# A change to a kernel

A Trainium2 kernel in raw Bass. Each change is traced through the code before it is run; then its result is given, and at the end why.

## The inputs

From the reference program:

~~~python
D_MODEL = 1024
BATCH = 1
SEQ = 256
DEPTH = 2
N_MEM = 256
EPS = 1e-6
NEG = -1e30
NSA_HEAD_DIM = 64
NSA_HEADS = (D_MODEL // 2) // NSA_HEAD_DIM
NSA_KV_GROUPS = 2
NSA_Q_WIDTH = NSA_HEADS * NSA_HEAD_DIM
NSA_KV_WIDTH = NSA_KV_GROUPS * NSA_HEAD_DIM
L_CMP = 32
D_CMP = 16
CMP_HIDDEN = 2 * NSA_HEAD_DIM
L_SLC = 64
N_SLC_SEL = 16
WINDOW = 512
Q_BLOCK = 128
FORCE_BONUS = 1.0e3
SGU_WIDTH = D_MODEL // 4
SGU_GROUPS = 4
SGU_CHUNK = 128
POOL_WIDTH = D_MODEL // 4
POOL_WINDOWS = (2, 4, 8, 16)
N_BRANCH = 3
IN_SPLITS = (NSA_Q_WIDTH, 6 * NSA_KV_WIDTH, 3 * NSA_HEADS, 2 * SGU_WIDTH, POOL_WIDTH, N_BRANCH * D_MODEL)
IN_WIDTH = NSA_Q_WIDTH + 6 * NSA_KV_WIDTH + 3 * NSA_HEADS + 2 * SGU_WIDTH + POOL_WIDTH + N_BRANCH * D_MODEL
XA_HEADS = 4
XA_HEAD_DIM = 128
XA_WIDTH = XA_HEADS * XA_HEAD_DIM
PEER_HEADS = 8
PEER_KEYS = 128
PEER_EXPERTS = PEER_KEYS * PEER_KEYS
PEER_QDIM = 128
PEER_TOPK = 16
PEER_BLOCK = 128
kernel_name = "hybrid_nsa_sgu_pool_peer_block"
~~~

The reference program's inputs, by name, type and shape:

~~~text
x: float32 [1, 256, 1024]
mem: float32 [1, 256, 1024]
mix_norm: float32 [2, 1024]
w_in: float32 [2, 1024, 5144]
nsa_q_norm: float32 [2, 64]
nsa_k_norm: float32 [2, 3, 64]
cmp_pe: float32 [2, 2, 32, 64]
cmp_w1: float32 [2, 2, 32, 64, 128]
cmp_w2: float32 [2, 2, 128, 64]
sgu_ln_g: float32 [2, 256]
sgu_ln_b: float32 [2, 256]
sgu_w: float32 [2, 4, 128, 128]
sgu_b: float32 [2, 4, 128]
pool_w: float32 [2, 4, 64, 64]
pool_scale: float32 [2, 256]
lift_a: float32 [2, 512, 1024]
lift_b: float32 [2, 256, 1024]
lift_c: float32 [2, 256, 1024]
w_out: float32 [2, 1024, 1024]
xa_norm: float32 [2, 1024]
mem_norm: float32 [2, 1024]
xa_wq: float32 [2, 1024, 512]
xa_wk: float32 [2, 1024, 512]
xa_wv: float32 [2, 1024, 512]
xa_q_norm: float32 [2, 128]
xa_k_norm: float32 [2, 128]
xa_wo: float32 [2, 512, 1024]
ffn_norm: float32 [2, 1024]
peer_wq: float32 [2, 1024, 1024]
peer_keys1: float32 [2, 128, 64]
peer_keys2: float32 [2, 128, 64]
peer_u: float32 [2, 16384, 1024]
peer_v: float32 [2, 16384, 1024]
~~~

## The kernel

This version passes the check below. Parts that the changes do not touch are left out, as marked.

~~~python
from contextlib import ExitStack
import numpy as np
import concourse.bass as bass
from concourse import mybir
F32 = mybir.dt.float32
F32R = mybir.dt.float32r
BF16 = mybir.dt.bfloat16
U32 = mybir.dt.uint32
ALU = mybir.AluOpType
ACT = mybir.ActivationFunctionType
AX = mybir.AxisListType
P = 128
DEPTH, D, S, MEM = 2, 1024, 256, 256
EPS, NEG = 1e-6, -1e30
HEADS, DK, KVG = 8, 64, 2
# ... lines 16 to 19 left out
SGU_W, SGU_G, POOL_W = 256, 4, 256
# ... lines 21 to 23 left out
T = S // P
KD = D // P
COL = 512
# ... lines 27 to 42 left out
ORDER = [(b, k) for b in BLOCKS for k in range(pieces_of(b))]
# ... lines 44 to 50 left out
ORDER[_at:_at + KD] = [(f"xo{n}", k) for n, k in ((0, 0), (1, 0), (0, 1), (1, 1), (0, 2), (0, 3), (1, 2), (1, 3))]
# ... lines 52 to 55 left out
LAST = {b: i + 1 for i, (b, _) in enumerate(ORDER)}
FIRST = {b: i for i, (b, _) in reversed(list(enumerate(ORDER)))}
XQ_DONE = (ORDER.index(("xq", 3)) + 1, LAST["xq"])
# ... lines 59 to 65 stand in the diff
GROUP = 4
UNITS = [(t, g, q) for g in range(KVG) for t in range(T) for q in range(GROUP)]
USES += [("s0", 0), ("s1", 1)]
for _u in range(len(UNITS)):
    USES += [(f"p_T{_u}", 2)]
    if _u + 2 < len(UNITS):
        USES += [(f"s{_u + 2}", _u % 2)]
# ... lines 73 to 83 stand in the diff
G_STEPS = S // G_TOK
HALF = KEYS // 2
# ... lines 86 to 97 left out
C_MIX, C_XA, C_FFN, C_MEM = 0, 8, 16, 24
C_QN, C_KN, C_XQN, C_XKN, C_PSC, C_SB, C_END = 32, 33, 36, 37, 38, 40, 44
# ... lines 100 to 126 left out
def trunk(nc, x, mem, stream, cols, parb, parr, lnrow, zgw, consts, pm, tril, out):
    ctx = ExitStack()
    with ctx:
# ... lines 130 to 136 left out
        X = sb("X", [P, T, D])
        h_rows = sb("h_rows", [P, KD, 2, S], F32R)
        h_hi, h_lo = h_rows[:, :, 0, :], h_rows[:, :, 1, :]
# ... lines 140 to 142 left out
        col = sb("col", [P, C_END])
# ... lines 144 to 159 left out
        memx, xn, junk = (region(n, T * D, T, D) for n in ("memx", "xn", "junk"))
        mk, mv, zq, sg, ot, tmp = (region(n, T * 512, T, 512) for n in ("mk", "mv", "zq", "sg", "o", "tmp"))
# ... lines 162 to 184 left out
        ob, vn = (region(n, T * SGU_W, T, SGU_W) for n in ("ob", "vn"))
        dT = region("dT", 512, 2, S)
        yT = region("yT", 512, 2, S)
# ... lines 188 to 195 left out
        merged = region("merged", T * D, T, D)
# ... lines 197 to 211 left out
        def rows_of(tag, kt):
            return (h2_hi, h2_lo) if tag in SECOND and kt < KD // 2 else (h_hi, h_lo)
# ... lines 214 to 256 left out
        acc = ctx.enter_context(nc.psum_tensor("acc", [P, 4, COL], F32))
# ... lines 258 to 273 left out
        PER = dict(
            layer_free=2, half_free=1,
# ... lines 276 to 282 stand in the diff
            sgw_ready=1, ln_mean=1, ln_sqrt=1, vn_ready=1, ob_ready=1,
# ... lines 284 to 296 left out
        turn, seen = {}, [0] * 4
# ... lines 298 to 310 left out
        def bank(name):
            return aux[:, turn[name][0], :]
        class Engine:
# ... lines 314 to 317 left out
            def wait(self, name, k=None):
                s = sig[name]
                self.e.wait_ge(s.sem, self.value(s, s.per if k is None else k))
# ... lines 321 to 323 left out
            def wait_drained(self, use):
                b, j = turn[use]
                self.e.wait_ge(drained[b].sem, self.value(drained[b], j + 1))
# ... lines 327 to 333 left out
            def wait_pieces(self, n):
                self.e.wait_ge(used, self.layer * PIECES + (SLOTS + n))
            def settle(self):
                self.e.sem_inc(settled, 1)
            def step(self, ins, name=None, drains=None, block=None):
                if drains is not None:
                    b, j = turn[drains]
                    ins.then_inc(drained[b].sem, 1)
                    drained[b].sent += 1
                    self.wait_drained(drains)
                elif block is not None:
                    s = sig[f"acc_free{PARITY[block]}"]
                    ins.then_inc(s.sem, 1)
                    s.sent += 1
                    self.wait_block(block)
                elif name is not None:
                    s = sig[name]
                    ins.then_inc(s.sem, 1)
                    s.sent += 1
                    self.e.wait_ge(s.sem, self.value(s, s.sent))
                else:
                    self.n += 1
                    ins.then_inc(self.own, 1)
                    self.e.wait_ge(self.own, self.n)
# ... lines 358 to 368 left out
        def _(sp):
# ... lines 370 to 384 left out
            for t in range(T):
                for i, dh in enumerate((1, 0)):
                    sp.wait_ge(rows_final, 2 * t + i + 1)
                    cs = slice(dh * COL, (dh + 1) * COL)
                    sp.dma_start(out[t * P:(t + 1) * P, cs], X[:, t, cs]).then_inc(out_done, 16)
            sp.wait_ge(out_done, 2 * T * 16)
        @block.gpsimd
        def _(pool):
            pool.sem_inc(lo_ready, HELD)
            for layer in range(DEPTH):
                for first, end in ((0, SHARED), (SHARED, PIECES)):
                    with pool.Fori(0, (end - first) // HELD) as i:
                        for k in range(HELD):
# ... lines 398 to 404 left out
                            nc.gpsimd.tensor_tensor(w_lo[:, k % SLOTS, :], raw[:, k // PER_CHUNK, k % PER_CHUNK, :],
                                                    w_hi[:, k % SLOTS, :].bitcast(F32), ALU.subtract).then_inc(lo_ready, 1)
        @block.scalar
        def _(act):
            def load_memory(a, at):
                act.dma_start(memx, mem.rearrange("(t p) d -> p t d", p=P)).then_inc(sig["mem_in"].sem, 16)
                act.dma_start(col[:], cols[at].rearrange("o p c -> p (o c)")).then_inc(sig["mem_in"].sem, 16)
            def memory_hi(a, i):
                a.wait_filled(f"mem_T{i}")
                src = bank(f"mem_T{i}").rearrange("p (k t) -> p k t", t=S)
                for k in range(2):
                    kt = 2 * i + k
                    a.step(nc.scalar.activation(h_hi[:, kt, :], src[:, k, :], ACT.Copy,
                                                scale=col[:, C_MEM + kt:C_MEM + kt + 1]), "mem_hi" if k else None)
# ... lines 419 to 422 left out
            act.dma_start(col[:], cols[0:1].rearrange("o p c -> p (o c)")).then_inc(mem_first, 16)
# ... lines 424 to 426 left out
            def hi_piece(k, turn_value, free_value):
                act.wait_ge(chunk_in[(k // PER_CHUNK) % RAW], turn_value)
                act.wait_ge(used, free_value)
                nc.scalar.activation(w_hi[:, k % SLOTS, :], raw[:, (k // PER_CHUNK) % RAW, k % PER_CHUNK, :],
                                     ACT.Copy).then_inc(hi_ready, 1)
            hi_piece(0, 16, 1)
            first.wait_filled("mem_T0")
            act.dma_start(X[:], x.rearrange("(t p) d -> p t d", p=P)).then_inc(x_in, 16)
# ... lines 435 to 444 left out
            for layer in range(DEPTH):
# ... lines 446 to 451 left out
                def hi(n, late=False):
                    for _ in range(n):
                        k = done[0]
                        hi_piece(k, layer * TURNS + (k // PER_TURN + 1) * 16, layer * PIECES + (k + 1))
                        done[0] += 1
                        for m in range(5):
                            if done[0] == LAST[f"z_m{m}"] + SLOTS:
                                due.append(m)
                                if not late:
                                    read_gates(due.pop())
                def read_gates(m):
                    b = f"z_m{m}"
                    a.wait_pieces(LAST[b])
# ... lines 465 to 477 stand in the diff
                                                    accum_out=xsq[:, 2 * n + t:2 * n + t + 1]),
# ... lines 479 to 492 left out
                for name, size, src in (("zgw", 256, zgw), ("w1", 4256, parb), ("sgw", 896, parr)):
                    act.dma_start(big[:, OFF[name]:OFF[name] + size],
                                  src[bass.ds(layer, 1)].rearrange("o p c -> p (o c)")).then_inc(params, 16)
# ... lines 496 to 499 left out
                act.dma_start(region("tril", 256), tril).then_inc(params, 16)
# ... lines 501 to 514 stand in the diff
                root(ssh, "qk_mean", "qk_sqrt")
                hi(5)
# ... lines 517 to 521 left out
                a.step(nc.scalar.activation(zg_parts, bank("zg_p")[:, 0:S], ACT.Copy), drains="zg_p")
# ... lines 523 to 529 left out
                a.step(nc.scalar.activation(hid_parts, bank("hid_p")[:, 0:CMP_HID], ACT.Copy), drains="hid_p")
                a.wait_filled("hid")
                a.step(nc.scalar.activation(hidT[:, :, :, 0:N_CMP], bank("hid")[:, 0:64].rearrange(
                    "p (c g n) -> p c g n", c=2, g=2)[:, :, :, 0:N_CMP], ACT.Gelu_apprx_tanh), drains="hid")
                a.wait_filled("zg")
                a.step(nc.scalar.activation(ng, bank("zg")[:, 0:48].rearrange("p (t c) -> p t c", t=T), ACT.Tanh,
                                            scale=0.5),
                       drains="zg")
# ... lines 538 to 542 left out
                for u, (t, g, q) in enumerate(UNITS):
                    w = P * (t + 1)
                    a.wait("s_ready", u + 1)
                    for br in range(2):
                        at = GROUP * br + q
                        a.step(nc.scalar.activation(sring[:, u % 2, br, 0:w], sring[:, u % 2, br, 0:w], ACT.Exp,
                                                    bias=nmx[:, u % 2, br:br + 1],
                                                    accum_out=sums[:, (u // GROUP) % 2, at:at + 1]),
                               "p_exp" if br == 1 else None)
                    if due:
                        read_gates(due.pop())
                    if u == 0:
                        a.wait("cs_ready")
# ... lines 556 to 579 stand in the diff
                    half_squares(n)
# ... lines 581 to 588 left out
                def x_exps(u):
                    a.wait("xs_ready", u + 1)
                    for t in range(T):
                        rows = bank(f"xs{u}")[:, t * MEM:(t + 1) * MEM]
# ... lines 593 to 595 left out
                def x_probs(u):
                    use = f"xp_T{u}"
                    a.wait_filled(use)
                    a.step(nc.scalar.activation(xpT[:, u], bank(use).rearrange("p (n s) -> p n s", n=4), ACT.Copy), drains=use)
# ... lines 600 to 607 left out
                x_exps(0)
                x_square(1)
# ... lines 610 to 628 stand in the diff
                    half_squares(n)
                    hi((3, 2)[n])
# ... lines 631 to 643 stand in the diff
                    at = slice(key, key + 1) if isinstance(i, int) else bass.ds(i * 4 + key, 1)
                    return experts[:, at, :].rearrange("p o t -> p (o t)")
                def key_out(i, key):
                    if in_halves(key):
                        per_body = 4 if key >= HALF else len(SUMMED)
                        act.wait_ge(sig["u_sum"].sem, layer * SUMS + i * per_body + sums_before(key + 1))
                        rows = key_rows(i, key)
                    else:
                        act.wait_ge(used, layer * PIECES + i * 8 + (PROJ + SLOTS + 2 * (key + 1)))
                        rows = acc[:, key % 4, 0:S]
                    nc.scalar.activation(key_rows(i, key), rows, ACT.Gelu_apprx_tanh).then_inc(sig["u_out"].sem, 1)
                def key_hi(i, key):
                    if key >= 2:
                        act.wait_ge(used, layer * PIECES + i * 8 + (SLOTS + PROJ + U_PIECES + 2 * (key - 1)))
                    nc.scalar.activation(eg[:, key % 2, 0, :], key_rows(i, key), ACT.Copy).then_inc(sig["eg_hi"].sem, 1)
# ... lines 659 to 734 left out
        def _(pe_):
# ... lines 736 to 741 left out
            def memory_T(e, i, start=False):
                if not start or i >= 2:
                    e.wait("mem_in")
                e.wait_bank_free(f"mem_T{i}")
# ... lines 746 to 756 left out
            for layer in range(DEPTH):
# ... lines 758 to 761 left out
                def fill(ins, use):
                    b, _ = turn[use]
                    ins.then_inc(filled[b].sem, 1)
                    filled[b].sent += 1
                def transposes(use, sources, waited=False):
                    if not waited:
                        e.wait_bank_free(use)
                    at = 0
                    for src in sources:
                        rows = src.shape[0]
# ... lines 772 to 791 stand in the diff
                        wk = slice(h * P, (h + 1) * P)
                        pe_.matmul(dst, w_hi[:, slot, wk], r_hi, start=first and h % 2 == 0, stop=False, skip_group_check=True)
                        pe_.matmul(dst, w_hi[:, slot, wk], r_lo, start=False, stop=False, skip_group_check=True)
                        ins = pe_.matmul(dst, w_lo[:, slot, wk], r_hi, start=False, stop=last, skip_group_check=True)
                    return ins
                def x_query_piece(at, slot, k0, first, last):
                    for i in range(2):
                        r_hi, r_lo = h_hi[:, k0 + i, :], h_lo[:, k0 + i, :]
                        for h in range(2):
                            dst = acc[:, at, h * S:(h + 1) * S]
# ... lines 802 to 806 left out
                def take(n):
                    for _ in range(n):
                        b, k = ORDER[done[0]]
                        first, last = done[0] == FIRST[b], done[0] == LAST[b] - 1
                        if first:
                            i = BLOCKS.index(b)
                            s = sig[f"acc_free{PARITY[b]}"]
                            pe_.wait_ge(s.sem, s.value(layer, i // 2))
                        pe_.wait_ge(lo_ready, layer * PIECES + (HELD + done[0] + 1))
                        slot = done[0] % SLOTS
# ... lines 817 to 822 stand in the diff
                        elif tag == "fu":
                            ins = query_piece(PARITY[b] * 2, slot, r_hi[:, kt, :], r_lo[:, kt, :], first, last)
                        for t in range(T if tag not in ("fu", "xa") else 0):
                            dst = acc[:, PARITY[b] * 2 + t, :]
                            ts = slice(t * P, (t + 1) * P)
                            pe_.matmul(dst, r_hi[:, kt, ts], w_hi[:, slot, :], start=first, stop=False)
                            pe_.matmul(dst, r_hi[:, kt, ts], w_lo[:, slot, :], start=False, stop=False)
                            ins = pe_.matmul(dst, r_lo[:, kt, ts], w_hi[:, slot, :], start=False, stop=last)
                        ins.then_inc(used, 1)
                        done[0] += 1
                for n in range(T):
                    if n == 0:
                        e.wait("half_free", 0)
                    else:
# ... lines 837 to 844 stand in the diff
                take(8)
# ... lines 846 to 848 left out
                take(8)
# ... lines 850 to 867 left out
                e.wait("q_twice")
# ... lines 869 to 949 left out
                for t in range(T):
                    for h in range(8):
# ... lines 952 to 955 left out
                        if t == T - 1 and h >= 6:
# ... lines 957 to 963 stand in the diff
                    if u + 2 < len(UNITS):
                        scores(u + 2)
                    take(1)
# ... lines 967 to 970 left out
                    for br in range(2):
# ... lines 972 to 980 left out
                    if u in (2, 3):
                        e.wait_drained("pc_T")
                        e.wait_drained("cmp_v")
                        e.wait_bank_free(f"oc{u - 2}")
# ... lines 985 to 999 stand in the diff
                    for t in range(T):
# ... lines 1001 to 1035 left out
                take(1)
                xvalues(1)
                take(3)
                xprobs(2)
                xprobs(3)
                xvalues(2)
                xvalues(3)
# ... lines 1043 to 1053 stand in the diff
                    dst = acc[:, q % 4, 0:S]
                    pe_.matmul(dst, wh, h_hi[:, kt, :], start=(kt == 0), stop=False)
                    pe_.matmul(dst, wh, h_lo[:, kt, :], start=False, stop=False)
                    return pe_.matmul(dst, w_lo[:, r % SLOTS, wk * P:(wk + 1) * P], h_hi[:, kt, :],
                                      start=False, stop=(kt == KD - 1))
                def key_both(r, kt):
                    q, wk = r // 2, kt % 4
# ... lines 1061 to 1068 left out
                def first_keys(k0, n=2):
                    for r in range(2 * k0, 2 * (k0 + n)):
# ... lines 1071 to 1073 left out
                        for k in range(4):
                            kt = (r % 2) * 4 + k
# ... lines 1076 to 1080 left out
                e.wait_block("pq1")
# ... lines 1082 to 1127 left out
                def value_piece(i, k0, r, start=False, stop=False):
# ... lines 1129 to 1133 left out
                    for t in range(T):
                        ts = slice(t * P, (t + 1) * P)
                        dst = acc[:, 2 * dh + t, :]
# ... lines 1137 to 1158 left out
                def last_pieces():
                    pe_.wait_ge(sig["eg_ready"].sem, layer * KEYS + KEYS)
                    pe_.wait_ge(lo_ready, layer * PIECES + (HELD + PROJ + U_PIECES + 2 * KEYS))
                    for t in range(T):
                        ts = slice(t * P, (t + 1) * P)
                        for dh, slot in ((1, 6 % SLOTS), (0, 7 % SLOTS)):
                            dst = acc[:, 2 * dh + t, :]
# ... lines 1166 to 1175 left out
        def _(dve):
# ... lines 1177 to 1184 left out
            def memory_lo(d, i):
                d.wait("mem_hi", i + 1)
                src = bank(f"mem_T{i}").rearrange("p (k t) -> p k t", t=S)
                for k in range(2):
                    kt = 2 * i + k
                    ins = V.scalar_tensor_tensor(out=h_lo[:, kt, :], in0=src[:, k, :], scalar=col[:, C_MEM + kt:C_MEM + kt + 1],
                                                 in1=h_hi[:, kt, :].bitcast(F32), op0=ALU.mult, op1=ALU.subtract)
                    if k:
                        d.step(ins, drains=f"mem_T{i}")
# ... lines 1194 to 1214 left out
            for layer in range(DEPTH):
                marks = counts()
                d = Engine(dve, layer, dve_step)
# ... lines 1218 to 1239 stand in the diff
                    for t in range(T):
                        d.step(V.tensor_scalar(dst[:, t, :], src[:, t, :], v[:, t:t + 1], None, ALU.mult),
                               name if t == T - 1 else None)
                def read_block(b, dsts, scale=None):
                    d.wait_pieces(LAST[b])
                    n = len(dsts)
                    for i, (t, c0, c1, dst) in enumerate(dsts):
                        src = acc[:, PARITY[b] * 2 + t, c0:c1]
# ... lines 1248 to 1255 left out
                rows_norm(ssx, X, xn, "xn_ready")
# ... lines 1257 to 1259 left out
                d.step(V.memset(hidT, 0.0))
# ... lines 1261 to 1275 stand in the diff
                d.step(V.tensor_tensor(mkh, mkh, ssh[:, 0:8].unsqueeze(2).broadcast_to((P, 8, XD)), ALU.mult), "mk_n")
# ... lines 1277 to 1281 left out
                for i in range(2):
                    d.wait_filled(f"mk_T{i}")
                    d.step(V.tensor_scalar(mkT[:, 2 * i:2 * i + 2, :], bank(f"mk_T{i}").rearrange("p (h m) -> p h m", h=2),
                                           col[:, C_XKN:C_XKN + 1], col[:, C_XQN:C_XQN + 1], ALU.mult, ALU.mult),
                           drains=f"mk_T{i}")
                for t in range(T):
                    src = zkv[:, t, 0:2, :].rearrange("p c (g d) -> p (c g) d", g=2).unsqueeze(2).broadcast_to((P, 4, 2, DK))
# ... lines 1289 to 1303 left out
                for c in range(2):
                    use = f"raw_T{c}"
                    d.wait_filled(use)
                    rows = bank(use).rearrange("p (g n l r) -> p g l n r", g=KVG, l=8, r=2)
                    for lh in range(2):
                        for r in range(2):
# ... lines 1310 to 1314 left out
                            if lh and r:
                                d.step(ins, drains=use)
# ... lines 1317 to 1322 left out
                for t in range(T):
                    for br in range(2):
                        r = ssh[:, 16 + 4 * br + 2 * t:18 + 4 * br + 2 * t].unsqueeze(2).unsqueeze(3).broadcast_to((P, 2, 2, DK))
                        src = zkv[:, t, 2 + 2 * br, :].rearrange("p (g c) -> p g c", g=2).unsqueeze(2).broadcast_to((P, 2, 2, DK))
# ... lines 1327 to 1336 left out
                for br in range(2):
# ... lines 1338 to 1340 left out
                    gain = col[:, C_KN + 1 + br:C_KN + 2 + br]
                    src = v[:, 0].rearrange("p (c j) -> p c j", c=2)
# ... lines 1343 to 1345 left out
                    d.step(V.tensor_scalar(k_late[:, br].rearrange("p c j -> p (c j)"), v[:, 1], gain, None, ALU.mult), drains=use)
                def query_rows(i):
                    use = f"q_T{i}"
                    d.wait_filled(use)
                    d.step(V.tensor_scalar(q_rows[:, 2 * i:2 * i + 2, :], bank(use).rearrange("p (h s) -> p h s", h=2),
                                           col[:, C_QN:C_QN + 1], None, ALU.mult), drains=use)
                def group_queries(n):
                    g, t = n // T, n % T
                    src = q_rows[:, GROUP * g:GROUP * (g + 1), t * P:(t + 1) * P]
                    dst, low = q_parts[:, t], slice(DK, P)
# ... lines 1356 to 1372 left out
                for t in range(T):
                    use = f"pool_d{t}"
                    d.wait_filled(use)
                    d.step(V.tensor_copy(dT[:, :, t * P:(t + 1) * P], bank(use)[:, 0:S].rearrange("p (m s) -> p m s", m=2)),
                           drains=use)
# ... lines 1378 to 1396 left out
                for t in range(T):
                    for g in range(SGU_G):
# ... lines 1399 to 1402 left out
                        if t == T - 1 and g == SGU_G - 1:
                            d.step(ins, drains="mixed")
# ... lines 1405 to 1409 left out
                for m in range(2):
                    ins = V.tensor_scalar(yT[:, m, :], bank("pool_y")[:, m * S:(m + 1) * S],
                                          col[:, C_PSC + m:C_PSC + m + 1], None, ALU.mult)
                    if m:
                        d.step(ins, drains="pool_y")
# ... lines 1415 to 1417 left out
                d.step(V.tensor_scalar(kc_rows[:, :, 0:N_CMP], bank("kc_T")[:, 0:32].rearrange("p (g n) -> p g n", g=2)[:, :, 0:N_CMP],
                                       col[:, C_KN:C_KN + 1], None, ALU.mult), drains="kc_T")
                def unit_scores(u):
# ... lines 1421 to 1424 left out
                    d.step(stt(sring[:, u % 2, :, 0:w], bank(use)[:, 0:2 * w].rearrange("p (h s) -> p h s", h=2), DK ** -0.5,
                               mask, ALU.mult, ALU.add), drains=use)
                    d.step(V.tensor_reduce(nmx[:, u % 2, :], sring[:, u % 2, :, 0:w], AX.X, ALU.max, negate=True), "s_ready")
                unit_scores(0)
                for n in range(2):
                    d.wait_filled(f"cmp_s{n}")
                    for t in range(T):
                        ins = stt(sc[:, t, n:8:2, :], bank(f"cmp_s{n}")[:, t * 64:(t + 1) * 64].rearrange("p (h n) -> p h n", h=4),
                                  DK ** -0.5, cneg[:, t, :].unsqueeze(1).broadcast_to((P, 4, 16)), ALU.mult, ALU.add)
                        if t:
                            d.step(ins, drains=f"cmp_s{n}")
# ... lines 1436 to 1441 left out
                def combine(use, shares, weights, dst):
# ... lines 1443 to 1446 left out
                    d.step(V.tensor_tensor(dst.rearrange("p (h c) -> p h c", h=8), bank(use).rearrange("p (h c) -> p h c", h=8),
                                           coef.unsqueeze(2).broadcast_to((P, 8, DK)), ALU.mult), drains=use)
                def combine_group(n, done):
# ... lines 1450 to 1452 left out
                    dst = ot[:, t, g * GROUP * DK:(g + 1) * GROUP * DK]
# ... lines 1454 to 1457 left out
                for u, (t, g, q) in enumerate(UNITS):
# ... lines 1459 to 1461 left out
                    d.step(V.tensor_copy(pT[:, u % 2, 0:n, :], bank(use)[:, 0:n * P].rearrange("p (n s) -> p n s", n=n)), drains=use)
# ... lines 1463 to 1468 left out
                    if u == 0:
                        d.wait("cs_exp")
                        d.step(V.tensor_tensor(sc, sc, cone.unsqueeze(2).broadcast_to((P, 2, 8, 16)), ALU.mult))
                        d.step(V.tensor_reduce(cmx, scf, AX.X, ALU.add))
                        d.step(V.tensor_scalar(cmx, cmx, 1e-30, None, ALU.max), "pc_ready")
                    if u == 1:
                        d.wait_filled("pc_T")
                        d.step(V.tensor_copy(pcT, bank("pc_T")[:, 0:256].rearrange("p (t s) -> p t s", t=2)), drains="pc_T")
# ... lines 1477 to 1484 stand in the diff
                d.wait_block("z_m5")
                def gate(branch, n):
# ... lines 1487 to 1489 left out
                    for t in range(T):
                        dst = merged[:, t, n * COL:(n + 1) * COL] if branch == 1 else tmp[:, t, :]
                        d.step(stt(dst, gates[:, t, gs], 1.0, acc[:, PARITY[b] * 2 + t, :], ALU.add, ALU.mult),
                               block=b if t else None)
                def merge(n, done=None):
                    cs = slice(n * COL, (n + 1) * COL)
# ... lines 1496 to 1515 stand in the diff
                        v = X[:, t, n * COL:(n + 1) * COL]
                        d.step(V.tensor_tensor(v, v, acc[:, PARITY[b] * 2 + t, :], ALU.add), block=b if t else None)
# ... lines 1518 to 1525 stand in the diff
                d.step(V.tensor_scalar(ssx, ssx, XD * EPS / D, XD * EPS * EPS, ALU.mult, ALU.add), "x_mean")
# ... lines 1527 to 1536 left out
                def x_scale(u):
# ... lines 1538 to 1540 left out
                    for t in range(T):
                        ins = V.tensor_scalar(xring[:, u, t, :], bank(use)[:, t * MEM:(t + 1) * MEM], coef[:, 2 * u + t:2 * u + t + 1],
                                              None, ALU.mult)
                        if t:
                            d.step(ins, drains=use)
                        else:
                            d.step(ins)
                def x_probs(u):
                    use = f"xp_T{u}"
                    d.wait_filled(use)
                    d.step(V.tensor_copy(xpT[:, u], bank(use).rearrange("p (n s) -> p n s", n=4)), drains=use)
# ... lines 1552 to 1569 left out
                xarg = xsums[:, 1, :]
                d.step(V.tensor_tensor(xarg.rearrange("p (h t) -> p h t", t=T), xarg.rearrange("p (h t) -> p h t", t=T),
# ... lines 1572 to 1583 stand in the diff
                    x_scale(u)
# ... lines 1585 to 1591 stand in the diff
                d.step(V.reciprocal(ssx, ssx))
                rows_norm(ssx, X, xn, "xn_ready")
# ... lines 1594 to 1599 left out
                def key_sum(i, key):
                    dve.wait_ge(used, layer * PIECES + i * 8 + (PROJ + SLOTS + 2 * (key + 1)))
                    at = slice(key, key + 1) if isinstance(i, int) else bass.ds(i * 4 + key, 1)
                    V.tensor_reduce(experts[:, at, :].rearrange("p o t -> p (o t)"),
                                    acc[:, key % 4, :].rearrange("p (n s) -> p s n", n=2),
                                    AX.X, ALU.add).then_inc(sig["u_sum"].sem, 1)
# ... lines 1606 to 1612 left out
                def keys_between(weight):
                    passed[0] += weight
                    while passed[0] >= SPACING:
                        passed[0] -= SPACING
                        while not in_halves(next_key[0]):
                            next_key[0] += 1
# ... lines 1619 to 1626 stand in the diff
                    for i in range(4):
                        use = f"ps{t}_{i}"
                        d.wait_filled(use)
                        d.step(V.tensor_scalar(rs[t][:, 4 * (i // 2):4 * (i // 2) + 4, i % 2, :],
                                               bank(use).rearrange("p (h k) -> p h k", h=4), ssx[:, t:t + 1], None, ALU.mult),
                               drains=use)
# ... lines 1633 to 1923 left out
~~~

## The check

Each version is built for the chip and then run in the instruction-level simulator with its race detector on. The run must end, and the outputs must be finite and agree with the reference within bounds. A version can fail by a data race, a semaphore race, a deadlock, NaN or inf, wrong values, a read of memory that it has not written, or a refusal by the build. The simulator fills memory that was never written with NaN and refuses most reads of bytes that still belong to an earlier tile.

## Change 1, to the kernel above

~~~diff
--- before.py
+++ after.py
@@ -59,7 +59,7 @@
 SHARED = PROJ + U_PIECES + V_PIECES // 2
 PARITY = {b: (i + 1) % 2 for i, b in enumerate(BLOCKS)}
 assert PROJ % HELD == 0
-USES = [(f"mem_T{i}", i) for i in range(4)] + [(f"mix_T{i}", i) for i in range(4)]
+USES = [(f"mem_T{i}", i) for i in range(4)] + [(f"mix_k{k}", k % 4) for k in range(8)]
 USES += [("mk_T0", 0), ("mk_T1", 1), ("zg_p", 2), ("raw_T0", 0), ("raw_T1", 1), ("kn_T0", 3), ("kn_T1", 0),
          ("q_T0", 1), ("hid_p", 2), ("pool_d0", 0), ("pool_d1", 3), ("hid", 2), ("zg", 1), ("q_T1", 0), ("cmp_k", 2), ("cmp_v", 3),
          ("q_T2", 1), ("q_T3", 0), ("mixed", 3), ("pool_y", 2), ("kc_T", 1), ("cmp_s0", 3), ("cmp_s1", 2)]
@@ -73,11 +73,11 @@
     if _u % GROUP == 0:
         USES += [(f"o{_u // GROUP}", 3)]
     USES += {1: [("pc_T", 2)], 2: [("oc0", 2)], 3: [("oc1", 2)]}.get(_u, [])
-USES += [("br_T2", 0), ("br_T0", 1), ("br_T1", 2)]
-USES += [(f"mg_T{i}", (i + 3) % 4) for i in range(4)] + [(f"xa_T{i}", (i + 3) % 4) for i in range(4)]
+USES += [("br_k4", 0), ("br_k5", 1), ("br_k0", 2), ("br_k1", 3), ("br_k2", 0), ("br_k3", 1)]
+USES += [(f"{r}_k{k}", (k + 2) % 4) for r in ("mg", "xa") for k in range(8)]
 USES += [("xs0", 0), ("xs1", 1), ("xs2", 2), ("xp_T0", 3), ("xs3", 0), ("xo_T0", 3), ("xp_T1", 1), ("xo_T1", 3), ("xp_T2", 2),
          ("xp_T3", 0), ("xo_T2", 1), ("xo_T3", 3)]
-USES += [(f"{r}_T{i}", (i + 2) % 4) for r in ("fu", "ff") for i in range(4)]
+USES += [(f"{r}_k{k}", (2, 0, 1, 3)[k % 4]) for r in ("fu", "ff") for k in range(8)]
 USES += [(f"ps0_{i}", i) for i in range(4)] + [(f"ps1_{i}", i) for i in range(4)]
 USES += [("slot_T0", 0), ("slot_T1", 1)]
 G_TOK = 8
@@ -276,7 +276,7 @@
             mem_in=32, params=16 * 6,
             mem_hi=4,
             x_sq=3, x_mean=3, x_sqrt=2, xn_ready=2,
-            hi_T=28, yrows_ready=1, q_twice=1,
+            hi_T=51, yrows_ready=1, q_twice=1,
             mk_mean=1, mk_sqrt=1, mk_n=1,
             rawd_ready=1, qk_mean=1, qk_sqrt=1, knd_ready=1, qn_ready=1, blk_ready=1,
             hidrep=1, kc_mean=1, kc_sqrt=1, kcd_ready=1,
@@ -465,13 +465,11 @@
                     for t in range(T):
                         a.step(nc.scalar.activation(gates[:, t, m * COL:(m + 1) * COL], acc[:, PARITY[b] * 2 + t, :],
                                                     ACT.Tanh, scale=0.5), block=b if t == T - 1 else None)
-                def hi_T(name, k0, nk, gain=1.0):
+                def hi_T(name, k, gain=1.0):
                     a.wait_filled(name)
-                    src = bank(name).rearrange("p (k t) -> p k t", t=S)
-                    for k in range(nk):
-                        scale = gain if isinstance(gain, float) else col[:, gain + k:gain + k + 1]
-                        a.step(nc.scalar.activation(rows_of(name[:2], k0)[0][:, k0 + k, :], src[:, k, :], ACT.Copy,
-                                                    scale=scale), "hi_T" if k == nk - 1 else None)
+                    scale = gain if isinstance(gain, float) else col[:, gain:gain + 1]
+                    a.step(nc.scalar.activation(rows_of(name[:2], k)[0][:, k, :], bank(name)[:, 0:S], ACT.Copy, scale=scale),
+                           "hi_T")
                 def half_squares(n):
                     for t in range(T):
                         a.step(nc.scalar.activation(junk[:, t, 0:COL], X[:, t, n * COL:(n + 1) * COL], ACT.Square,
@@ -501,14 +499,16 @@
                 hi(1)
                 act.dma_start(big[:, OFF["pm"]:OFF["pm"] + 1536], pm).then_inc(params, 16)
                 hi(1)
-                for i in range(2):
-                    hi_T(f"mix_T{i}", 2 * i, 2, C_MIX + 2 * i)
+                for k in range(4):
+                    hi_T(f"mix_k{k}", k, C_MIX + k)
                 hi(3)
-                a.wait_pieces(14)
-                hi_T("mix_T2", 4, 2, C_MIX + 4)
+                for k in (4, 5):
+                    a.wait_pieces(9 + k)
+                    hi_T(f"mix_k{k}", k, C_MIX + k)
                 hi(2)
-                a.wait_pieces(16)
-                hi_T("mix_T3", 6, 2, C_MIX + 6)
+                for k in (6, 7):
+                    a.wait_pieces(9 + k)
+                    hi_T(f"mix_k{k}", k, C_MIX + k)
                 hi(4)
                 root(ssh[:, 0:8], "mk_mean", "mk_sqrt")
                 hi(24)
@@ -556,24 +556,25 @@
                         a.step(nc.scalar.activation(sc, sc, ACT.Exp), "cs_exp")
                     if u == len(UNITS) - 1:
                         a.wait_pieces(LAST["z_m5"] - 2)
-                        hi_T("br_T2", 4, 2)
+                        for k in (4, 5):
+                            hi_T(f"br_k{k}", k)
                     hi(2, u < len(UNITS) - 1)
                 for k in range(2):
                     a.step(nc.scalar.activation(h_hi[:, 6 + k, :], yT[:, k, :], ACT.Copy), "hi_T" if k else None)
                 read_gates(5)
                 hi(4)
-                for i in range(2):
-                    hi_T(f"br_T{i}", 2 * i, 2, 0.5)
+                for k in range(4):
+                    hi_T(f"br_k{k}", k, 0.5)
                 hi(4)
                 a.step(nc.scalar.activation(st[:, 96:97], ident[:, 0:1], ACT.Sqrt))
                 hi(5)
                 for n in range(2):
-                    for i in (2 * n, 2 * n + 1):
-                        hi_T(f"mg_T{i}", 2 * i, 2, 0.5)
+                    for k in range(4 * n, 4 * n + 4):
+                        hi_T(f"mg_k{k}", k, 0.5)
                     hi((7, 10)[n])
                 for n in range(2):
-                    for i in (2 * n, 2 * n + 1):
-                        hi_T(f"xa_T{i}", 2 * i, 2, C_XA + 2 * i)
+                    for k in range(4 * n, 4 * n + 4):
+                        hi_T(f"xa_k{k}", k, C_XA + k)
                     if n == 1:
                         hi(2)
                     a.wait_block(f"out{n}")
@@ -610,19 +611,19 @@
                 x_exps(1)
                 x_probs(0)
                 hi(1)
-                hi_T("xo_T0", 0, 1)
+                hi_T("xo_T0", 0)
                 x_probs(1)
-                hi_T("xo_T1", 1, 1)
+                hi_T("xo_T1", 1)
                 x_exps(2)
                 x_exps(3)
                 hi(3)
-                hi_T("xo_T2", 2, 1)
+                hi_T("xo_T2", 2)
                 hi(1)
-                hi_T("xo_T3", 3, 1)
+                hi_T("xo_T3", 3)
                 hi(2)
                 for n in range(2):
-                    for i in (2 * n, 2 * n + 1):
-                        hi_T(f"fu_T{i}", 2 * i, 2, C_FFN + 2 * i)
+                    for k in range(4 * n, 4 * n + 4):
+                        hi_T(f"fu_k{k}", k, C_FFN + k)
                     if n == 1:
                         hi(2)
                     a.wait_block(f"xo{n}")
@@ -631,13 +632,12 @@
                 a.wait("x_mean", 3)
                 a.step(nc.scalar.activation(ssx, ssx, ACT.Sqrt), "x_sqrt")
                 hi(3)
-                for i in range(2):
-                    hi_T(f"ff_T{i}", 2 * i, 2, C_FFN + 2 * i)
-                    hi(1)
-                for i in range(2, 4):
-                    a.wait_pieces(FIRST["pq1"] + 2 * (i - 1))
-                    hi_T(f"ff_T{i}", 2 * i, 2, C_FFN + 2 * i)
-                    hi(1)
+                for k in range(8):
+                    if k >= 4:
+                        a.wait_pieces(FIRST["pq1"] + (k - 4) + 1)
+                    hi_T(f"ff_k{k}", k, C_FFN + k)
+                    if k % 2:
+                        hi(1)
                 hi(4)
                 assert done[0] == PROJ + SLOTS
                 def key_rows(i, key):
@@ -772,20 +772,21 @@
                         ins = pe_.transpose(bank(use)[:, at:at + rows], src, ident[0:rows, 0:rows])
                         at += rows
                     fill(ins, use)
-                def rows_T(uses, src, k0=0):
-                    for i, use in enumerate(uses):
-                        transposes(use, [src[:, t, k * P:(k + 1) * P] for k in (k0 + 2 * i, k0 + 2 * i + 1)
-                                         for t in range(T)])
+                def rows_T(tag, src, ks, k0=0):
+                    for k in ks:
+                        transposes(f"{tag}_k{k}", [src[:, t, (k - k0) * P:(k - k0 + 1) * P] for t in range(T)])
                 def rows_there(tag, kt):
-                    rows = (tag, kt if tag == "xo" else kt // 2)
+                    rows = ("y", 0) if tag == "br" and kt >= 6 else (tag, kt // 2 if tag == "mem" else kt)
                     if rows not in waited:
                         waited.add(rows)
-                        if (tag, kt) == ("br", 6):
+                        if rows == ("y", 0):
                             e.wait("yrows_ready")
+                        elif tag == "mem":
+                            e.wait_drained(f"mem_T{kt // 2}")
                         elif tag == "xo":
                             e.wait_drained(f"xo_T{kt}")
                         else:
-                            e.wait_drained(f"{tag}_T{kt // 2}")
+                            e.wait_drained(f"{tag}_k{kt}")
                 def query_piece(at, slot, r_hi, r_lo, first, last):
                     for h in range(4):
                         dst = acc[:, at + h // 2, (h % 2) * S:(h % 2 + 1) * S]
@@ -817,6 +818,8 @@
                         tag, row = ROWS.get(b.rstrip("01"), ("mix", 0))
                         kt = row + k if tag != "xa" else 2 * (k % 4)
                         rows_there(tag, kt)
+                        if tag == "xa":
+                            rows_there(tag, kt + 1)
                         r_hi, r_lo = rows_of(tag, kt)
                         if tag == "xa":
                             ins = x_query_piece(PARITY[b] * 2 + k // 4, slot, 2 * (k % 4), k % 4 == 0, k % 4 == 3)
@@ -837,8 +840,10 @@
                         e.wait("layer_free", 0)
                     take((8, 3)[n])
                 e.wait("xn_ready", 1)
-                rows_T([f"mix_T{i}" for i in range(4)], xn)
-                take(21)
+                rows_T("mix", xn, range(4))
+                take(4)
+                rows_T("mix", xn, range(4, 8))
+                take(17)
                 e.wait("mk_n")
                 for i in range(2):
                     transposes(f"mk_T{i}", [mk[:, t, h * XD:(h + 1) * XD] for h in (2 * i, 2 * i + 1) for t in range(T)])
@@ -957,7 +962,7 @@
                             fill(ins, f"cmp_s{h % 2}")
                 for u, (t, g, q) in enumerate(UNITS):
                     if u == len(UNITS) - 1:
-                        rows_T(["br_T2"], ob)
+                        rows_T("br", ob, (4, 5), 4)
                     take(1)
                     e.wait("p_exp", u + 1)
                     transposes(f"p_T{u}", [sring[:, u % 2, br, c * P:(c + 1) * P] for br in range(2) for c in range(t + 1)])
@@ -985,15 +990,15 @@
                         fill(pe_.matmul(bank(f"oc{u - 2}"), pcT[:, u - 2, :], vblk, start=True, stop=True), f"oc{u - 2}")
                 take(4)
                 e.wait("o_ready")
-                rows_T(["br_T0", "br_T1"], ot)
+                rows_T("br", ot, range(4))
                 take(9)
                 for n in range(2):
                     e.wait("merged_ready", n + 1)
-                    rows_T([f"mg_T{i}" for i in (2 * n, 2 * n + 1)], merged, 4 * n)
+                    rows_T("mg", merged, range(4 * n, 4 * n + 4))
                     take((7, 10)[n])
                 for n in range(2):
                     e.wait_block(f"out{n}")
-                    rows_T([f"xa_T{i}" for i in (2 * n, 2 * n + 1)], X, 4 * n)
+                    rows_T("xa", X, range(4 * n, 4 * n + 4))
                     take((4, 5)[n])
                 def xscores(u):
                     e.wait_bank_free(f"xs{u}")
@@ -1043,11 +1048,13 @@
                 take(3)
                 for n in range(2):
                     e.wait_block(f"xo{n}")
-                    rows_T([f"fu_T{i}" for i in (2 * n, 2 * n + 1)], X, 4 * n)
+                    rows_T("fu", X, range(4 * n, 4 * n + 4))
                     take((3, 7)[n])
                 e.wait("xn_ready", 2)
-                rows_T([f"ff_T{i}" for i in range(4)], xn)
-                take(7)
+                rows_T("ff", xn, range(4))
+                take(2)
+                rows_T("ff", xn, range(4, 8))
+                take(5)
                 def key_in(r, kt):
                     q, wk = r // 2, kt % 4
                     wh = w_hi[:, r % SLOTS, wk * P:(wk + 1) * P]
@@ -1218,22 +1225,18 @@
                 hiT = [0]
                 def stt(o, i0, s, i1, op0, op1):
                     return V.scalar_tensor_tensor(out=o, in0=i0, scalar=s, in1=i1, op0=op0, op1=op1)
-                def lo_T(name, k0, nk, gain=1.0, src=None):
+                def lo_T(name, k, gain=1.0, src=None):
                     hiT[0] += 1
                     d.wait("hi_T", hiT[0])
-                    r_hi, r_lo = rows_of(name[:2], k0)
-                    if src is None:
-                        src = bank(name).rearrange("p (k t) -> p k t", t=S)
-                    for k in range(nk):
-                        dst, hi = r_lo[:, k0 + k, :], r_hi[:, k0 + k, :].bitcast(F32)
-                        g = gain if isinstance(gain, float) else col[:, gain + k:gain + k + 1]
-                        ins = stt(dst, src[:, k, :], g, hi, ALU.mult, ALU.subtract)
-                        if k < nk - 1:
-                            d.step(ins)
-                        elif name in turn:
-                            d.step(ins, drains=name)
-                        else:
-                            d.step(ins, name)
+                    r_hi, r_lo = rows_of(name[:2], k)
+                    g = gain if isinstance(gain, float) else col[:, gain:gain + 1]
+                    d.step(stt(r_lo[:, k, :], bank(name)[:, 0:S], g, r_hi[:, k, :].bitcast(F32), ALU.mult, ALU.subtract), drains=name)
+                def lo_y():
+                    hiT[0] += 1
+                    d.wait("hi_T", hiT[0])
+                    for k in range(2):
+                        d.step(stt(h_lo[:, 6 + k, :], yT[:, k, :], 1.0, h_hi[:, 6 + k, :].bitcast(F32), ALU.mult, ALU.subtract),
+                               "yrows_ready" if k else None)
                 def mean(v, n, name):
                     d.step(V.tensor_scalar(v, v, 1.0 / n, EPS, ALU.mult, ALU.add), name)
                 def rows_norm(v, src, dst, name):
@@ -1261,15 +1264,15 @@
                 d.step(V.memset(kc_rows, 0.0))
                 d.step(V.memset(blk, 0.0))
                 read_block("mem_k", [(t, 0, COL, mk[:, t, :]) for t in range(T)], ssm)
-                for i in range(2):
-                    lo_T(f"mix_T{i}", 2 * i, 2, C_MIX + 2 * i)
+                for k in range(4):
+                    lo_T(f"mix_k{k}", k, C_MIX + k)
                 mkh = mk.rearrange("p t (h c) -> p (t h) c", c=XD)
                 tmph = tmp.rearrange("p t (h c) -> p (t h) c", c=XD)
                 d.step(V.tensor_tensor(tmph, mkh, mkh, ALU.mult))
                 d.step(V.tensor_reduce(ssh[:, 0:8], tmph, AX.X, ALU.add))
                 mean(ssh[:, 0:8], XD, "mk_mean")
-                for i in (2, 3):
-                    lo_T(f"mix_T{i}", 2 * i, 2, C_MIX + 2 * i)
+                for k in range(4, 8):
+                    lo_T(f"mix_k{k}", k, C_MIX + k)
                 read_block("mem_v", [(t, 0, COL, mv[:, t, :]) for t in range(T)], ssm)
                 d.wait("mk_sqrt")
                 d.step(V.reciprocal(ssh[:, 0:8], ssh[:, 0:8]))
@@ -1477,8 +1480,9 @@
                     if u in (2, 3):
                         combine(f"oc{u - 2}", ng[:, u - 2, 0:24:3], cmx[:, (u - 2) * 8:(u - 1) * 8], ot[:, u - 2, :])
                     if u == len(UNITS) - 1:
-                        lo_T("br_T2", 4, 2)
-                        lo_T("yrows_ready", 6, 2, src=yT)
+                        for k in (4, 5):
+                            lo_T(f"br_k{k}", k)
+                        lo_y()
                     if q == GROUP - 1:
                         combine_group(u // GROUP, "o_ready" if u == len(UNITS) - 1 else None)
                 d.wait_block("z_m4")
@@ -1496,20 +1500,20 @@
                     d.step(V.tensor_tensor(merged[:, :, cs], merged[:, :, cs], tmp, ALU.add), done)
                 gate(1, 0)
                 gate(2, 0)
-                for i in range(2):
-                    lo_T(f"br_T{i}", 2 * i, 2, 0.5)
+                for k in range(4):
+                    lo_T(f"br_k{k}", k, 0.5)
                 merge(0)
                 gate(1, 1)
                 gate(0, 0)
                 merge(0, "merged_ready")
                 gate(2, 1)
                 merge(1)
-                for i in range(2):
-                    lo_T(f"mg_T{i}", 2 * i, 2, 0.5)
+                for k in range(4):
+                    lo_T(f"mg_k{k}", k, 0.5)
                 gate(0, 1)
                 merge(1, "merged_ready")
-                for i in range(2, 4):
-                    lo_T(f"mg_T{i}", 2 * i, 2, 0.5)
+                for k in range(4, 8):
+                    lo_T(f"mg_k{k}", k, 0.5)
                 def add_block(b, n):
                     d.wait_pieces(LAST[b])
                     for t in range(T):
@@ -1518,8 +1522,8 @@
                 def add_rows(block, tag, gain, k):
                     for n in range(2):
                         add_block(f"{block}{n}", n)
-                        for i in (2 * n, 2 * n + 1):
-                            lo_T(f"{tag}_T{i}", 2 * i, 2, gain + 2 * i)
+                        for k in range(4 * n, 4 * n + 4):
+                            lo_T(f"{tag}_k{k}", k, gain + k)
                     d.wait("x_sq", k)
                     d.step(V.tensor_tensor(ssx, xsq[:, 0:2], xsq[:, 2:4], ALU.add))
                 add_rows("out", "xa", C_XA, 2)
@@ -1572,12 +1576,12 @@
                                        ssx.unsqueeze(1).broadcast_to((P, 2, T)), ALU.add))
                 root_guess(xr[:, 4:8], xarg)
                 d.step(V.tensor_copy(xval, xarg))
-                lo_T("xo_T0", 0, 1)
+                lo_T("xo_T0", 0)
                 root_step(xr[:, 4:8], xval, xtmp, ROOT_SCALE)
                 root_step(xr[:, 4:8], xval, xtmp, 1.0)
                 root_step(xr[:, 4:8], xval, xtmp, 1.0)
                 x_bias(2)
-                lo_T("xo_T1", 1, 1)
+                lo_T("xo_T1", 1)
                 x_top(3)
                 x_bias(3)
                 for u in (2, 3):
@@ -1585,7 +1589,7 @@
                 for u in (2, 3):
                     x_probs(u)
                 for u in (2, 3):
-                    lo_T(f"xo_T{u}", u, 1)
+                    lo_T(f"xo_T{u}", u)
                 add_rows("xo", "fu", C_FFN, 3)
                 mean(ssx, D, "x_mean")
                 d.wait("x_sqrt", 2)
@@ -1619,8 +1623,8 @@
                         if next_key[0] <= EXP_AT:
                             sum_keys(next_key[0] + 1)
                 read_queries(0)
-                for i in range(4):
-                    lo_T(f"ff_T{i}", 2 * i, 2, C_FFN + 2 * i)
+                for k in range(8):
+                    lo_T(f"ff_k{k}", k, C_FFN + k)
                 read_queries(1)
                 d.step(V.tensor_copy(ranks, iota16.unsqueeze(1).unsqueeze(3).broadcast_to((P, 2, TOPK, PH))))
                 def read_scores(t):
~~~

### Trace

1. Hunks in order.
- `USES`: `mix_T0..3` become `mix_k0..7` on banks k%4. `br`, `mg`, `xa`, `fu` and `ff` likewise become one bank use per k.
- `PER`: `hi_T` goes from 28 to 51.
- ScalarE: `hi_T` handles one k, reads `bank(name)[:, 0:S]`, and signals every time. The mix, br, mg, xa, fu and ff calls are relooped, with new `wait_pieces(9 + k)` and `FIRST["pq1"] + (k - 4) + 1`.
- TensorE: `rows_T` is per k, `rows_there` keys per row, `xa` waits for two rows, `take(21)` becomes 4 + 17, and the ff `take(7)` becomes 2 + 5.
- VectorE: `lo_T` is per k, `lo_y` is split off, and the callers are relooped.

2. Does 51 match the increments? ScalarE signals: mix 8, br 4,5 2, y 1 (`"hi_T" if k else None`), br 0..3 4, mg 8, xa 8, xo 4, fu 8, ff 8. The sum is 51. VectorE advances `hiT[0]` 8+2+1+4+8+8+4+8+8 = 51 times, in the same order. Layer 1 therefore starts its waits at 51 on both sides. The count closes.

3. Bank turns. mix: banks 0,1,2,3,0,1,2,3. Transposing `mix_k4` waits for `mix_k0` to drain in bank 0. `lo_T` drains k0 to k3 after `read_block("mem_k")`, which needs only pieces already taken by `take((8, 3)[n])`. The later VectorE work on `mk` lies after those four drains. So k4 to k7 get their banks without any later ScalarE step.

4. Could mix rows overwrite memory rows still being read? Pieces 8 to 15 are `mem_v`, if the unseen order is plain. Row 4 is then index 12, consumed at count 13; `wait_pieces(9 + k)` gives 13, 14, 15, 16 for rows 4 to 7. The old waits 14 and 16 for the pairs agree. Rows 0 to 3 had no wait before. `rows_of` sends low rows of some tags to `h2`, and the transposes still follow 11 taken pieces. No earlier overwrite appears.

5. Can `take(4)` before `rows_T("mix", xn, range(4, 8))` deadlock? It takes the count from 11 to 15, so index 14 must have been converted by ScalarE before the latter waits on `mix_k4`. The first fill of `mix_k0` already requires 11 converted pieces; after it comes `hi(3)`, so at least 14 are certain. One more must come from the lead built earlier. `hi_piece` lets conversion run SLOTS ahead, and the end assertion `done[0] == PROJ + SLOTS` shows the kernel using that lead. The static slots `6 % SLOTS` and `7 % SLOTS` in bodies of 8 suggest that 8 is a multiple of SLOTS. The exact count at this place lies in left-out lines, so this remains a possible hang, not a shown one.

6. The opposite direction: with a lead of 4, 15 pieces would be converted at mix, and `hi(3)` would convert index 17, needing 14 consumed; `take(4)` gives 15. `hi(2)` after k5 would need 16 consumed. TensorE reaches index 15 after filling k4 to k7, which by step 3 needs no hi of k4 or later. `wait_pieces(16)` for k7 is met the same way. No cycle there.

7. The ff split. From the block sizes PROJ is 160: 16 memory, 80 mix, 16 br, 16 out, 8 xq, 8 xo, 16 pq. Backward, TensorE stands at 153 before ff, and `FIRST["pq1"]` is 152. ScalarE ends at 160+SLOTS, so at ff_k4 it has 154+SLOTS converted. `take(2)` needs 155, which is there. The hi after ff_k3 converts 153+SLOTS and needs 154 consumed: `take(2)` follows fills that depend on fu drains and on `xn_ready`, whose `x_sqrt` ScalarE sends before the ff steps. ff_k7 waits for 156, which comes in `take(5)`; before it only the banks of ff_k0..3 must drain, and those lo steps follow `read_queries(0)`, needing only pq0. No cycle.

8. Is row 4 of fu dead at count 153? The old code waited 154 for rows 4,5 and 156 for rows 6,7, so the left-out order must put pq1's rows 4 to 7 first. If they ascend, 153, 154, 155, 156 are exact. The order within a pair is unseen; no printed line contradicts it.

9. br. `br_k4` and `br_k5` take banks 0 and 1 after s14 and s15. s15 is filled at unit 13, and its drain is required for exp 15 in any case, so k5 waits on nothing new. `br_k1` in bank 3 follows o3, drained before `o_ready`. `br_k0` in bank 2 follows p_T15. `br_k2` and `br_k3` follow k4 and k5, whose lo steps precede `combine_group` signalling `o_ready`. The source slice `k - k0` is 0 and 1 for `ob`. Closed.

10. mg and xa: banks 2,3,0,1 twice each. The second half needs the drains of the first, which VectorE issues before `merged_ready` 2 or beside `add_block`. fu: banks 2,0,1,3 follow xp_T2, xp_T3, xo_T2, xo_T3. Order in `USES` equals order of issue.

11. Row waits. `xa` contracts rows kt and kt+1 and now calls `rows_there` for both. `br` rows 6,7 share key `("y", 0)` and wait `yrows_ready`, which `lo_y` signals on its second step. `mem` still waits on `mem_T{kt // 2}`. Everything else waits on its own k. Whether the first-key lines (1071 to 1080) wait per row cannot be seen; a leftover `_T` name would be a missing key.

12. PSUM collisions. The Trainium skill's PSUM page says two engines in one bank and quadrant collide, reads included. For the rows split here, ScalarE reads k+1 while VectorE reads k, on different banks; the same bank is filled again only after `drains`. Two transposes fill disjoint 128-column halves, and that page says the flag clears bits, not data. Reads of `[:, 0:S]` cover exactly 256 written columns.

13. Operands: fp32 PSUM sources, `col[:, gain:gain + 1]` as pointer scalar, and integer gains take the column branch. The xo calls keep gain 1.0. These are the old forms with one k.

14. Forecast: the counts, bank turns and row waits agree. The riskiest new ordering is TensorE's `take(4)` before `mix_k4`, carried by the conversion lead of `hi_piece`; that lead is partly unseen. A pass is expected, a hang the main alternative.

Verdict before the run: it passes the check (chance of passing: 78 in 100).

### Result

The version deadlocked.

~~~text
DeadlockException: Deadlock detected!
simulate(): machine quiescent with 24 timeline(s) still parked — deadlock:
  Core 0: DVE waits for ACT, ACT waits for DVE.
  The program has branches, so an instruction said to be still to come may never run.
  Core 0: DVE is stuck at I-11544 (TensorTensor, kernel.py:1528): x_sq (Sem113) is 2 and must be >= 7. ACT I-1168 (Activation, kernel.py:475) would add 1, but comes 75 instructions after I-1043, where ACT is stuck; 3 more instructions would add to it.
  Core 0: ACT is stuck at I-1043 (Activation, kernel.py:588): xq_rows (Sem147) is 0 and must be >= 1. DVE I-11549 (TensorCopy, kernel.py:1533) would add 1, but comes 3 instructions after I-11544, where DVE is stuck; 1 mo
~~~

## Trying a fix

The message sets VectorE waiting at line 1528 for `x_sq` to reach 7, with 2 there, and ScalarE waiting at line 588 for `xq_rows`, which VectorE adds only three instructions later. Its end is cut. `PER` gives `x_sq` three counts a layer, so layer 0 never asks for 7, and `add_rows("out", "xa", C_XA, 2)` should ask for 2, already there. The change renamed the inner loop of `add_rows` from `i` to `k`, which is also its parameter. After `n == 1` that loop leaves `k` at 7, so `d.wait("x_sq", k)` asks for 7. The call for `fu` has the same fault through the same line. The repair must keep the parameter intact; renaming the loop variable does so at the source. No other printed loop of the change overwrites a parameter read later.

~~~diff
--- before.py
+++ after.py
@@ -1523,6 +1523,6 @@
                     for n in range(2):
                         add_block(f"{block}{n}", n)
-                        for k in range(4 * n, 4 * n + 4):
-                            lo_T(f"{tag}_k{k}", k, gain + k)
+                        for kt in range(4 * n, 4 * n + 4):
+                            lo_T(f"{tag}_k{kt}", kt, gain + kt)
                     d.wait("x_sq", k)
                     d.step(V.tensor_tensor(ssx, xsq[:, 0:2], xsq[:, 2:4], ALU.add))
~~~

With `kt` in the loop, the two calls wait for 2 and 3 counts of `x_sq` in layer 0, both of which ScalarE supplies without `xq_rows` being late. The row uses, gains and `hi_T` counts stay as the change set them. The patch adds no count or space. The risk is what the stop hid: the finer `fu` and `ff` steps, the order of the pieces within `pq1`, and the second layer. The printed counts support them, so a pass is likely. Chance of passing: 87 in 100.

The patched version passed the check.

The run confirms the cause: with the loop variable renamed to `kt`, the check passes; the patched version was not run on a chip. The patch cures the fault and gives up no part of the change. The forecast's clause "without `xq_rows` being late" holds only through the order of the waits. The third `x_sq` count does lie behind ScalarE's wait for `xq_rows`; the wait for 2 comes first and lets VectorE reach the steps that signal it.

## Why change 1 failed

A Python function has one local scope, and a `for` loop in it opens no new one, so a loop target with a parameter's name rebinds the parameter for the rest of the call. Before the change the inner loop used `i`, and `k` was still the caller's number at the wait.

A chip would hang too (not run): the wait is part of the program, and the Trainium skill's page on debugging hangs lists unsatisfiable semaphore waits as a cause.

The trace in hindsight. Step 10 was the place. It passed over this caller with "beside `add_block`", counting bank turns only. Step 1 had listed such callers merely as "relooped". The unchanged line after the loop, `d.wait("x_sq", k)`, was never quoted. Step 14 is therefore false where it says that "the counts, bank turns and row waits agree": the count asked of `x_sq` does not.

The printed hunk has the header `def add_rows(block, tag, gain, k):`, the new `for k in`, and that wait within a few lines. Running the last trip by hand and comparing the result with `x_sq=3` in `PER`, over two layers, shows a count beyond reach.

Step 13 noted that integer gains take the column branch, which is true, but that closes only the use of `k` inside the loop.

The total of 51 in step 2 is right, yet it covers `hi_T` alone. The possible hang in step 5, at `take(4)`, is not the one reported; the patched version keeps that line and passed.

To carry over. When a change renames a loop variable inside a Python function that emits the kernel, compare the new name with the function's parameters and other local names, and trace each later use of that name, semaphore wait values above all.
